# Interleaving the key/value weight split and first key projection with the end of the query front phase, and reordering sync-queue loads in the key/value phase

A Trainium2 kernel in raw Bass, reviewed for correctness before it was run.

## The reference

~~~python
import math
import jax, jax.numpy as jnp
from jax import lax
import numpy as np
D_MODEL = 1024
BATCH = 1
SEQ = 1024
DEPTH = 2
GRID_W = 64
CTX_LEN = 256
D_MIX = D_MODEL
HEAD_DIM = 64
A_WIDTH = D_MIX // 2
A_HEADS = A_WIDTH // HEAD_DIM
A_KV_HEADS = A_HEADS // 4
A_GROUP = A_HEADS // A_KV_HEADS
B_WIDTH = D_MIX // 4
B_GROUPS = B_WIDTH // HEAD_DIM
CHUNK = 128
C_WIDTH = D_MIX // 4
C_HEADS = C_WIDTH // HEAD_DIM
C_QK_DIM = HEAD_DIM // 2
D_FF = 256 * ((8 * D_MODEL // 3 + 255) // 256)
CONV_W = 3
Q_BLOCK = 128
ROPE_THETA = 10000.0
EPS = 1e-6
N_MOD = 6
IN_SIZES = (A_WIDTH, A_KV_HEADS * HEAD_DIM, A_KV_HEADS * HEAD_DIM,
            B_WIDTH, B_WIDTH,
            C_WIDTH, C_WIDTH, C_WIDTH)
IN_SPLITS = tuple(int(s) for s in np.cumsum(IN_SIZES)[:-1])
D_IN = int(sum(IN_SIZES))
kernel_name = "hybrid_headgroup_dit_block"
def rms_norm(x, g):
    xf = x.astype(jnp.float32)
    y = xf * lax.rsqrt(jnp.mean(xf * xf, axis=-1, keepdims=True) + EPS)
    return (y * g.astype(jnp.float32)).astype(x.dtype)
def modulate(h, shift, scale):
    return h * (1 + scale) + shift
def axial_rope(rows, dim):
    row = jnp.repeat(jnp.arange(rows, dtype=jnp.float32), GRID_W)
    col = jnp.tile(jnp.arange(GRID_W, dtype=jnp.float32), rows)
    n_ax = dim // 4
    inv = ROPE_THETA ** (-jnp.arange(n_ax, dtype=jnp.float32) / n_ax)
    ang = jnp.concatenate([row[:, None] * inv, col[:, None] * inv], axis=-1)
    return jnp.cos(ang), jnp.sin(ang)
def apply_rope(x, cos, sin):
    shp = (1, cos.shape[0]) + (1,) * (x.ndim - 3) + (cos.shape[-1],)
    c, s = cos.reshape(shp), sin.reshape(shp)
    xf = x.astype(jnp.float32)
    h = x.shape[-1] // 2
    x1, x2 = xf[..., :h], xf[..., h:]
    return jnp.concatenate([x1 * c - x2 * s, x1 * s + x2 * c], axis=-1).astype(x.dtype)
def gqa_attend(q, k, v):
    s = jnp.einsum('bqhgd,bshd->bhgqs', q, k).astype(jnp.float32) * (q.shape[-1] ** -0.5)
    p = jax.nn.softmax(s, axis=-1).astype(v.dtype)
    return jnp.einsum('bhgqs,bshd->bqhgd', p, v)
def diff_attend(q, k, v, lam):
    scale = q.shape[-1] ** -0.5
    s1 = jnp.einsum('bqhd,bshd->bhqs', q[..., 0, :], k[..., 0, :]).astype(jnp.float32) * scale
    s2 = jnp.einsum('bqhd,bshd->bhqs', q[..., 1, :], k[..., 1, :]).astype(jnp.float32) * scale
    a = (jax.nn.softmax(s1, axis=-1) - lam * jax.nn.softmax(s2, axis=-1)).astype(v.dtype)
    return jnp.einsum('bhqs,bshd->bqhd', a, v)
def sweep_blocks(fn, q):
    b, n = q.shape[:2]
    nb = n // Q_BLOCK
    qb = jnp.moveaxis(q.reshape((b, nb, Q_BLOCK) + q.shape[2:]), 1, 0)
    out = jnp.moveaxis(lax.map(fn, qb), 0, 1)
    return out.reshape((b, n) + out.shape[3:])
def chunk_spatial_gate(u, v, w_s, b_s):
    bsz, t, _ = v.shape
    vc = v.reshape(bsz, t // CHUNK, CHUNK, B_GROUPS, HEAD_DIM)
    mixed = jnp.einsum('gpq,bcqgd->bcpgd', w_s, vc) + b_s.T[None, None, :, :, None]
    return u * mixed.reshape(bsz, t, B_WIDTH)
def dwconv(h, w, b):
    ch = h.shape[-1]
    y = lax.conv_general_dilated(h, w[:, None, :], window_strides=(1,),
                                 padding=((CONV_W // 2, CONV_W // 2),),
                                 dimension_numbers=('NWC', 'WIO', 'NWC'),
                                 feature_group_count=ch)
    return y + b
def conv_ffn(h, w_up, w_conv, b_conv, w_down):
    z = dwconv(h @ w_up, w_conv, b_conv)
    g, val = jnp.split(z, 2, axis=-1)
    return (jax.nn.silu(g) * val) @ w_down
def project(h, w_in, gq_a, gk_a, rope):
    b, t, _ = h.shape
    qa, ka, va, ub, vb, qc, kc, vc = jnp.split(h @ w_in, IN_SPLITS, axis=-1)
    qa = rms_norm(qa.reshape(b, t, A_HEADS, HEAD_DIM), gq_a)
    ka = rms_norm(ka.reshape(b, t, A_KV_HEADS, HEAD_DIM), gk_a)
    va = va.reshape(b, t, A_KV_HEADS, HEAD_DIM)
    qc = qc.reshape(b, t, C_HEADS, 2, C_QK_DIM)
    kc = kc.reshape(b, t, C_HEADS, 2, C_QK_DIM)
    vc = vc.reshape(b, t, C_HEADS, HEAD_DIM)
    if rope is not None:
        cos_a, sin_a, cos_c, sin_c = rope
        qa, ka = apply_rope(qa, cos_a, sin_a), apply_rope(ka, cos_a, sin_a)
        qc, kc = apply_rope(qc, cos_c, sin_c), apply_rope(kc, cos_c, sin_c)
    return qa, ka, va, ub, vb, qc, kc, vc
def token_mix(p, k_a, v_a, k_c, v_c, lam, lam_init, gv_b, w_s, b_s, g_sub_c, w_out, blocked):
    qa, _, _, ub, vb, qc, _, _ = p
    b, t = qa.shape[:2]
    qa = qa.reshape(b, t, A_KV_HEADS, A_GROUP, HEAD_DIM)
    fa = lambda q: gqa_attend(q, k_a, v_a)
    fc = lambda q: diff_attend(q, k_c, v_c, lam)
    if blocked:
        oa, oc = sweep_blocks(fa, qa), sweep_blocks(fc, qc)
    else:
        oa, oc = fa(qa), fc(qc)
    ob = chunk_spatial_gate(jax.nn.gelu(ub), rms_norm(jax.nn.gelu(vb), gv_b), w_s, b_s)
    oc = rms_norm(oc, g_sub_c) * (1.0 - lam_init)
    y = jnp.concatenate([oa.reshape(b, t, A_WIDTH), ob, oc.reshape(b, t, C_WIDTH)], axis=-1)
    return y @ w_out
def setup_inputs(seed: int = 0) -> dict:
    key = jax.random.key(seed)
    ks = jax.random.split(key, 26)
    nrm = lambda k, shp: jax.random.normal(k, shp, jnp.float32)
    L, D = DEPTH, D_MODEL
    return {
        "x": nrm(ks[0], (BATCH, SEQ, D)),
        "c": nrm(ks[1], (BATCH, D)),
        "ctx": nrm(ks[2], (BATCH, CTX_LEN, D)),
        "c_ctx": nrm(ks[3], (D,)),
        "w_mod": nrm(ks[4], (L, D, N_MOD * D)) * (0.5 * D ** -0.5),
        "b_mod": nrm(ks[5], (L, N_MOD * D)) * 0.01,
        "g_pre_mix": 1.0 + 0.02 * nrm(ks[6], (L, D)),
        "g_post_mix": 1.0 + 0.02 * nrm(ks[7], (L, D)),
        "w_in": nrm(ks[8], (L, D, D_IN)) * D ** -0.5,
        "gq_a": 1.0 + 0.02 * nrm(ks[9], (L, HEAD_DIM)),
        "gk_a": 1.0 + 0.02 * nrm(ks[10], (L, HEAD_DIM)),
        "gv_b": 1.0 + 0.02 * nrm(ks[11], (L, B_WIDTH)),
        "w_s": nrm(ks[12], (L, B_GROUPS, CHUNK, CHUNK)) * CHUNK ** -0.5,
        "b_s": nrm(ks[13], (L, B_GROUPS, CHUNK)) * 0.02,
        "lam_q1": nrm(ks[14], (L, C_QK_DIM)) * 0.1,
        "lam_k1": nrm(ks[15], (L, C_QK_DIM)) * 0.1,
        "lam_q2": nrm(ks[16], (L, C_QK_DIM)) * 0.1,
        "lam_k2": nrm(ks[17], (L, C_QK_DIM)) * 0.1,
        "g_sub_c": 1.0 + 0.02 * nrm(ks[18], (L, HEAD_DIM)),
        "w_out": nrm(ks[19], (L, D_MIX, D)) * D_MIX ** -0.5,
        "g_pre_ffn": 1.0 + 0.02 * nrm(ks[20], (L, D)),
        "g_post_ffn": 1.0 + 0.02 * nrm(ks[21], (L, D)),
        "w_up": nrm(ks[22], (L, D, 2 * D_FF)) * D ** -0.5,
        "w_conv": nrm(ks[23], (L, CONV_W, 2 * D_FF)) * CONV_W ** -0.5,
        "b_conv": nrm(ks[24], (L, 2 * D_FF)) * 0.02,
        "w_down": nrm(ks[25], (L, D_FF, D)) * D_FF ** -0.5,
    }
def reference(x, c, ctx, c_ctx, w_mod, b_mod, g_pre_mix, g_post_mix, w_in, gq_a, gk_a, gv_b,
              w_s, b_s, lam_q1, lam_k1, lam_q2, lam_k2, g_sub_c, w_out, g_pre_ffn, g_post_ffn,
              w_up, w_conv, b_conv, w_down):
    n = x.shape[1]
    rows = n // GRID_W
    rope = axial_rope(rows, HEAD_DIM) + axial_rope(rows, C_QK_DIM)
    xc = ctx
    sc, scc = jax.nn.silu(c), jax.nn.silu(c_ctx)
    for l in range(DEPTH):
        last = l == DEPTH - 1
        lam_init = 0.8 - 0.6 * math.exp(-0.3 * l)
        mx = [m[:, None, :] for m in jnp.split(sc @ w_mod[l] + b_mod[l], N_MOD, axis=-1)]
        mc = jnp.split(scc @ w_mod[l] + b_mod[l], N_MOD, axis=-1)
        lam = (jnp.exp(jnp.sum(lam_q1[l] * lam_k1[l]).astype(jnp.float32))
               - jnp.exp(jnp.sum(lam_q2[l] * lam_k2[l]).astype(jnp.float32)) + lam_init)
        px = project(modulate(rms_norm(x, g_pre_mix[l]), mx[0], mx[1]), w_in[l], gq_a[l], gk_a[l], rope)
        pc = project(modulate(rms_norm(xc, g_pre_mix[l]), mc[0], mc[1]), w_in[l], gq_a[l], gk_a[l], None)
        _, ka_c, va_c, _, _, _, kc_c, vc_c = pc
        _, ka_x, va_x, _, _, _, kc_x, vc_x = px
        k_a = jnp.concatenate([ka_c, ka_x], axis=1)
        v_a = jnp.concatenate([va_c, va_x], axis=1)
        k_c = jnp.concatenate([kc_c, kc_x], axis=1)
        v_c = jnp.concatenate([vc_c, vc_x], axis=1)
        mix_x = token_mix(px, k_a, v_a, k_c, v_c, lam, lam_init, gv_b[l], w_s[l], b_s[l],
                          g_sub_c[l], w_out[l], True)
        x = x + mx[2] * rms_norm(mix_x, g_post_mix[l])
        if not last:
            mix_c = token_mix(pc, ka_c, va_c, kc_c, vc_c, lam, lam_init, gv_b[l], w_s[l], b_s[l],
                              g_sub_c[l], w_out[l], False)
            xc = xc + mc[2] * rms_norm(mix_c, g_post_mix[l])
        fx = conv_ffn(modulate(rms_norm(x, g_pre_ffn[l]), mx[3], mx[4]), w_up[l], w_conv[l], b_conv[l], w_down[l])
        x = x + mx[5] * rms_norm(fx, g_post_ffn[l])
        if not last:
            fc = conv_ffn(modulate(rms_norm(xc, g_pre_ffn[l]), mc[3], mc[4]), w_up[l], w_conv[l], b_conv[l], w_down[l])
            xc = xc + mc[5] * rms_norm(fc, g_post_ffn[l])
    return x
_drawn_inputs = setup_inputs
def setup_inputs(seed=0):
    import zlib
    import numpy as np
    out = dict(_drawn_inputs(seed))
    spreads = {}
    factors = {'g_pre_mix': 6.336,
     'g_post_mix': 6.464,
     'gq_a': 8.0,
     'gk_a': 8.0,
     'gv_b': 8.0,
     'b_s': 8.0,
     'lam_q1': 8.0,
     'lam_k1': 6.3,
     'lam_q2': 5.409,
     'lam_k2': 3.505,
     'g_sub_c': 55.915,
     'g_pre_ffn': 5.271,
     'g_post_ffn': 7.007,
     'b_conv': 5.467}
    for name, (base, spread) in spreads.items():
        noise = np.random.default_rng([zlib.crc32(name.encode()), seed]).standard_normal(out[name].shape)
        drawn = base * np.exp(spread * noise) if base else spread * noise
        out[name] = __import__('jax').numpy.asarray(drawn.astype(out[name].dtype))
    for name, factor in factors.items():
        out[name] = (out[name] * factor).astype(out[name].dtype)
    return out
~~~

## The kernel before

This version passed the check below.

Parts that the change does not touch are left out, as marked.

~~~python
from contextlib import ExitStack
import numpy as np
import concourse.bass as bass
from concourse import mybir
F32 = mybir.dt.float32
F32R = mybir.dt.float32r
ALU = mybir.AluOpType
ACT = mybir.ActivationFunctionType
AX = mybir.AxisListType.X
P = 128
DEPTH = 2
D = 1024
SEQ = 1024
CTX_LEN = 256
GRID_W = 64
HD = 64
AH = 8
AKV = 2
BW = 256
BG = BW // HD
CH = 4
CD = HD // 2
DFF = 2816
D_IN = 2048
N_MOD = 6
EPS = 1e-6
ROPE_THETA = 10000.0
KD = D // P
CT = CTX_LEN // P
NT = (CTX_LEN + SEQ) // P
NF = DFF // P
TOK = NT * P
CTXV, LATV = 1, 0
SHIFT_MIX, SCALE_MIX, GATE_MIX, SHIFT_FFN, SCALE_FFN, GATE_FFN = range(N_MOD)
LAM_INIT = [0.8 - 0.6 * float(np.exp(-0.3 * l)) for l in range(DEPTH)]
KV_COLS = [(1536, 2048, 0), (512, 768, 512)]
KV_N = 768
KC0, VC0, KA0, VA0 = 0, 256, 512, 640
Q_COLS = [(0, 512, 0), (768, 1280, 512), (1280, 1536, 1024)]
Q_N = 1280
QA0, UB0, VB0, QC0 = 0, 512, 768, 1024
V_GMIX = 0
V_GFFN = V_GMIX + KD
V_TAP = V_GFFN + KD
V_BCONV = V_TAP + 3 * 2 * NF
V_BS = V_BCONV + 2 * NF
V_N = V_BS + BG
QB_AT = 152416
KEYS_AT = 162656
KVW_AT = 57248
KVH_AT = 81824
KVH_END = 98208
WO_AT = 160000
QW_AT = 49056
QW_END = 143360
Y_AT = 151456
X_AT = 57248
X_SLOT = 16384
DC_AT = 73632
UC_AT = (81824, 198560)
TC_AT = 223136
UH_AT = 171936
# ... lines 63 to 99 left out
class Phase:
# ... lines 101 to 109 left out
    def sb(self, name, shape, dt=F32):
        return self.ctx.enter_context(self.nc.sbuf_tensor(f"{self.name}_{name}", shape, dt))
# ... lines 112 to 126 left out
    def ps(self, name, shape, dt=F32):
        return self.ctx.enter_context(self.nc.psum_tensor(f"{self.name}_{name}", shape, dt))
    def sem(self, name):
        self.sems.append(self.nc.alloc_semaphore(f"{self.name}_{name}"))
        return self.sems[-1]
class Banks:
    def __init__(self, nc, name):
        self.ctx = ExitStack()
        self.all = self.ctx.enter_context(nc.psum_tensor(name, [P, 4096], F32))
# ... lines 136 to 148 left out
class SplitLoad:
    RING = 4
    def __init__(self, ph, dram, cols, n):
        self.dram, self.cols, self.n = dram.rearrange("(k p) c -> k p c", p=P), cols, n
        self.raw = ph.sb("w_raw", [P, self.RING, n])
        self.hi, self.lo = ph.sb("w_hi", [P, KD, n], F32R), ph.sb("w_lo", [P, KD, n], F32R)
        self.loaded = [ph.sem(f"w_loaded{i}") for i in range(self.RING)]
        self.hi_done, self.lo_done = ph.sem("w_hi_done"), ph.sem("w_lo_done")
    def sync(self, e):
        for k in range(KD):
# ... lines 159 to 174 left out
class NormTurn:
    def __init__(self, ph, c, which, hT_d, t0):
# ... lines 177 to 180 left out
        self.hf = ph.sb("hf", [P, 2, KD, P])
        self.hs = ph.sb("hs", [P, 2, 2, KD, P], F32R)
        self.ss_done, self.ms_done, self.rs_done = (ph.sem(f"nt_{n}") for n in ("ss_done", "ms_done", "rs_done"))
        self.xn_done = ph.sem("nt_xn_done")
# ... lines 185 to 223 left out
    def scalar_hi(self, e, r, u, q, used=None):
        e.wait_ge(self.mod_done, r * 8 + 16)
        e.wait_ge(self.stored[u], q * 16 + 16)
        if used is not None:
            e.wait_ge(used, r + 1)
        e.copy(self.hs[:, u, 0], self.hf[:, u]).then_inc(self.hi_done, 1)
    def vector_lo(self, e, r, u):
        e.wait_ge(self.hi_done, r + 1)
        e.tensor_tensor(self.hs[:, u, 1], self.hf[:, u], self.hs[:, u, 0], ALU.subtract).then_inc(self.lo_done, 1)
    def sync_store(self, e, r, u):
        e.wait_ge(self.lo_done, r + 3)
        e.dma_start(self.hT_d[r + self.t0], self.hs[:, u].bitcast(F32)).then_inc(self.stored[u], 16)
    def sync_end(self, e, n):
        for u in range(2):
# ... lines 238 to 240 left out
class Setup:
# ... lines 242 to 263 left out
    def gpsimd(self, e):
        e.memset(self.rows[:, 1, :], 0.0).then_inc(self.zeroed, 1)
    def load(self, e):
        l, c, inp = self.l, self.c, self.inp
        e.wait_ge(self.zeroed, 1)
# ... lines 269 to 307 left out
class Modulation:
    CW, GRP = 512, 4
    NG = N_MOD * D // (CW * GRP)
    USES = {0: (("shift", 0, 0), ("scale", 0, 2)), 1: (("gate", 2, 0), ("shift", 1, 2)), 2: (("scale", 1, 0), ("gate", 5, 2))}
# ... lines 312 to 331 left out
    def select(self, e):
        e.wait_ge(self.zeroed, 1)
        for v in range(2):
            e.tensor_copy(self.sel[0:24, :, v], self.cs[0].ident[0:24, 0:24]).then_inc(self.sel_done, 1)
    def load(self, e, n):
        l, g = self.groups[n // KD]
        if n >= self.ring:
            e.wait_ge(self.w_used, n - self.ring + 1)
        e.dma_start(self.wm[:, n % self.ring], self.w_v[l, g, n % KD]).then_inc(self.w_in[n % self.ring], 16)
    def chunk(self, e, n):
# ... lines 342 to 344 left out
        if k == 0:
# ... lines 346 to 352 left out
            for j in range(self.GRP):
                r = (l * self.NG + g) * self.GRP + j
                e.matmul(acc[32 * j:32 * j + 32, :], self.sel[0:24, r, :], self.bias[0:24, :], start=True, stop=False)
        e.wait_ge(self.w_in[n % self.ring], 16 * (n // self.ring + 1))
        for j in range(self.GRP):
# ... lines 358 to 402 left out
def pre_phase(nc, cs, inp, mod_d, ql):
    with Phase(nc, "pre") as ph:
# ... lines 405 to 411 left out
        def _(e):
            for v, src in ((LATV, inp["c"].rearrange("b d -> (b d)")), (CTXV, inp["c_ctx"])):
                e.dma_start(cond[:, :, v], src.rearrange("(k p) -> p k", p=P), allow_slow_non_contiguous=True).then_inc(cond_in, 16)
            ql.load_x(e, 0)
            for i in range(ql.HEAD // 2):
                ql.load_w(e, i)
            for n in range(KD):
                m.load(e, n)
            for i in range(ql.HEAD // 2, KD // 2):
                ql.load_w(e, i)
            ql.load_x(e, 1)
        @block.scalar
        def _(e):
            e.dma_start(c.ident[:, :], inp["ident"]).then_inc(ident_in, 16)
            m.load_bias(e)
            s.load(e)
            e.wait_ge(cond_in, 32)
            e.wait_ge(zeroed, 1)
            e.activation(c.act[:, :, 0:2], cond[:, :, :], ACT.Silu).then_inc(act_done, 1)
            ql.square(e, 0)
            for k in range(ql.HEAD):
                ql.split_hi(e, k)
            ql.norm(e, 0)
            s.scalar(e)
# ... lines 436 to 472 left out
class QueryLoads:
    HEAD = 4
    def __init__(self, nc, ph, l, c, x_of, w_in, tiles, x=None):
# ... lines 476 to 489 left out
        self.ss, self.ms, self.rs = (at(f"n_{m}", [P, 2]) for m in ("ss", "ms", "rs"))
        self.w_raw = at("w_raw", [P, KD, Q_N], keep=True)
        self.w_lo, self.w_hi = at("w_lo", [P, KD, Q_N], F32R), at("w_hi", [P, KD, Q_N], F32R)
        self.sqj = at("sqj", [P, D])
        self.x_stored = ph.sem(f"qw{l}_x_stored")
        self.x_in, self.w_loaded = [ph.sem(f"qw{l}_x_in{i}") for i in range(2)], [ph.sem(f"qw{l}_w_loaded{i}") for i in range(KD // 2)]
        self.w_hi_done, self.w_lo_done = ph.sem(f"qw{l}_w_hi_done"), ph.sem(f"qw{l}_w_lo_done")
        self.ss_done, self.stat_done, self.xn_done = ph.sem(f"qw{l}_ss_done"), ph.sem(f"qw{l}_stat_done"), ph.sem(f"qw{l}_xn_done")
    def load_x(self, e, i):
# ... lines 499 to 519 left out
    def norm(self, e, i):
# ... lines 521 to 523 left out
        e.mul(self.x[:, u, :], self.x[:, u, :], self.rs[:, u:u + 1]).then_inc(self.xn_done, 1)
    def split_hi(self, e, k):
        e.wait_ge(self.w_loaded[k // 2], 48)
        e.copy(self.w_hi[:, k, :], self.w_raw[:, k, :]).then_inc(self.w_hi_done, 1)
    def split_lo(self, e, k):
        e.wait_ge(self.w_hi_done, k + 1)
        e.tensor_tensor(self.w_lo[:, k, :], self.w_raw[:, k, :], self.w_hi[:, k, :], ALU.subtract).then_inc(self.w_lo_done, 1)
def front_phase(nc, l, c, first_bank, ql, hT_d, q_d, y_d, rope_in, tiles, n_queries, ahead, kl):
    N, NQ = len(tiles), n_queries
    with Phase(nc, f"fr{l}") as ph:
        w_hi, w_lo, w_lo_done, x, xn_done = ql.w_hi, ql.w_lo, ql.w_lo_done, ql.x, ql.xn_done
        rope = ph.sb("rope", [P, NT, 2, HD + CD])
        hf = ph.sb("hf", [P, 2, KD, P])
        hs = ph.sb("hs", [P, 2, 2, KD, P], F32R)
        raw = ph.sb("raw", [P, 2, AH * HD + 2 * CH * CD])
        gu = ph.sb("gu", [P, 4, 2 * BW])
# ... lines 540 to 546 left out
        qs = ph.sb("qs", [P, 2, AH + CH, P], F32R)
        qp = [first_bank[:, 0:512], first_bank[:, 512:1024], ph.ps("qp", [P, 512])]
        hp = ph.ps("hT_turn", [P, KD, P])
        tp = ph.ps("q_turn", [P, 3, 4, P])
        PIECES = ((0, 512), (512, 1024), (1024, Q_N))
# ... lines 552 to 554 left out
        p_done = [ph.sem(f"p{j}_done") for j in range(3)]
        ev = [ph.sem(f"ev{j}") for j in range(3)]
        sqv_done = ph.sem("sqv_done")
        PA, PC = 10, 5
# ... lines 559 to 571 left out
        def _(e):
# ... lines 573 to 575 left out
            def store_h(i):
                e.wait_ge(lo_done, 2 * i + 2)
                e.dma_start(hT_d[tiles[i]], hs[:, i % 2].bitcast(F32)).then_inc(h_stored[i % 2], 16)
            def store_q(i):
                u, b = i % 2, tiles[i] // 2
# ... lines 581 to 594 left out
            for i in range(N + 2):
# ... lines 596 to 599 left out
                if i == NQ:
                    e.wait_ge(p_done[2], NQ)
                    for r in range(2):
                        e.wait_ge(h_stored[r], 16)
                        kl.load_h(e, r)
                if 0 <= i - 1 < NQ:
                    store_q(i - 1)
                if 0 <= i - 2 < NQ and i % 2 == 1:
                    store_ob((i - 2) // 2)
                if i == 3:
                    kl.first(e)
            for u in range(2):
                e.wait_ge(h_stored[u], 16 * (N // 2))
# ... lines 613 to 615 left out
        def _(e):
            def hi(i, h):
                u = i % 2
                e.wait_ge(mod_done, KD * i + 4 * h + 4)
                if i >= 2 and h == 0:
                    e.wait_ge(h_stored[u], 16 * (i // 2))
                    if i - 2 < NQ:
                        e.wait_ge(p_done[2], i - 1)
                e.copy(hs[:, u, 0, 4 * h:4 * h + 4, :], hf[:, u, 4 * h:4 * h + 4, :]).then_inc(hi_done, 1)
            def evac_a(i):
                e.wait_ge(p_done[0], i + 1)
                if i >= 2:
                    e.wait_ge(pa, PA * (i - 2) + 3)
                e.copy(raw[:, i % 2, 0:AH * HD], qp[0]).then_inc(ev[0], 1)
            def evac_b(i):
                u = i % 2
                e.wait_ge(p_done[1], i + 1)
                if i >= 4:
                    e.wait_ge(ob_done, (i - 4) // 2 + 1)
                e.activation(gu[:, i % 4, :], qp[1], ACT.Gelu_apprx_tanh).then_inc(ev[1], 1)
                e.wait_ge(ev[1], i + 1)
                if i:
                    e.wait_ge(sqv_done, i)
                e.activation(junk[:, :], gu[:, i % 4, BW:], ACT.Square, scale=BW ** -0.5, accum_out=ssv[:, u:u + 1]).then_inc(sqv_done, 1)
            def evac_c(i):
                e.wait_ge(p_done[2], i + 1)
                if i >= 2:
                    e.wait_ge(pc, PC * (i - 2) + 1)
                e.copy(raw[:, i % 2, AH * HD:], qp[2][:, 0:2 * CH * CD]).then_inc(ev[2], 1)
            def queries_out(i, g):
                u = i % 2
                e.wait_ge(turned, turn_at(i, g) + 1)
                if g == 0 and i >= 2:
                    e.wait_ge(q_stored[u], 48 * (i // 2))
                e.copy(qs[:, u, 4 * g:4 * g + 4, :], tp[:, bank(i, g)]).then_inc(evac, 1)
            if not ahead:
                ql.split_hi(e, 0)
            for h in range(2):
                hi(0, h)
            if l:
                e.wait_ge(ql.x_stored, 16 * (N - 2))
            for k in range(ql.HEAD if ahead else 1, KD):
                ql.split_hi(e, k)
            for i in range(N):
                if 0 <= i - 1 < NQ:
                    evac_c(i - 1)
                if i + 1 < N:
                    ql.square(e, i + 1)
                    ql.norm(e, i + 1)
                if i < NQ:
                    evac_a(i)
                if 0 <= i - 1 < NQ:
                    for g in range(2):
                        queries_out(i - 1, g)
                if i + 1 < N:
                    hi(i + 1, 0)
                if i < NQ:
                    evac_b(i)
                if i + 1 < N:
                    hi(i + 1, 1)
                if 0 <= i - 1 < NQ:
                    queries_out(i - 1, 2)
                if i == NQ:
                    for k in range(KD):
                        kl.split_hi(e, k)
            if NQ == N:
                evac_c(N - 1)
                for g in range(4):
                    for k in (2 * g, 2 * g + 1):
                        kl.split_hi(e, k)
                    if g < 3:
                        queries_out(N - 1, g)
        @block.gpsimd
        def _(e):
            def stats_v(i):
                u = i % 2
                e.wait_ge(sqv_done, i + 1)
                if i >= 2:
                    e.wait_ge(vn_done, i - 1)
                e.tensor_tensor(msv[:, u:u + 1], ssv[:, u:u + 1], c.eps[:, 0:1], ALU.add).then_inc(rv_done, 1)
                e.wait_ge(rv_done, 2 * i + 1)
                e.tensor_tensor(rv[:, u:u + 1], msv[:, u:u + 1], c.minus_half[:, 0:1], ALU.pow).then_inc(rv_done, 1)
            def stats_q(i):
                e.wait_ge(pa, PA * i + 2)
                e.tensor_tensor(msq[:, :], ssq[:, :], c.eps_hd[:, 0:AH], ALU.add).then_inc(rq_done, 1)
                e.wait_ge(rq_done, 2 * i + 1)
                e.tensor_tensor(rq[:, :], msq[:, :], c.minus_half[:, 0:AH], ALU.pow).then_inc(rq_done, 1)
            def post_c(i):
                u, at = i % 2, PC * i
                e.wait_ge(ev[2], i + 1)
                if i:
                    e.wait_ge(pc, at)
# ... lines 708 to 725 left out
        def _(e):
# ... lines 727 to 734 left out
            def project(i, j):
# ... lines 736 to 739 left out
                if i:
                    e.wait_ge(ev[j], i)
                if i == 0 and j == 0:
                    out = qp[j][:, 0:b - a]
                    for k in range(KD):
                        e.wait_ge(ql.w_hi_done, k + 1)
                        e.matmul(out, hs[:, u, 1, k, :], w_hi[:, k, a:b], start=k == 0, stop=False)
                        e.matmul(out, hs[:, u, 0, k, :], w_hi[:, k, a:b], start=False, stop=False)
                    for k in range(KD):
                        e.wait_ge(w_lo_done, k + 1)
                        ins = e.matmul(out, hs[:, u, 0, k, :], w_lo[:, k, a:b], start=False, stop=k == KD - 1)
                    ins.then_inc(p_done[j], 1)
                    return
                for k in range(KD):
                    ins = product(e, qp[j][:, 0:b - a], (hs[:, u, 0, k, :], hs[:, u, 1, k, :]),
                                  (w_hi[:, k, a:b], w_lo[:, k, a:b]), k == 0, k == KD - 1)
                ins.then_inc(p_done[j], 1)
            def emptied(i, g):
                n = turn_at(i, g) - 3
                if n >= 0 and n % 7 == 6:
                    e.wait_ge(ob_done, n // 7 + 1)
                elif n >= 0:
                    e.wait_ge(evac, 6 * (n // 7) + n % 7 + 1)
            def turn_q(i, g):
                if g == 0:
                    e.wait_ge(pa, PA * i + PA)
                if g == 2:
                    e.wait_ge(sc_done, 2 * i + 2)
                emptied(i, g)
                for j in range(4):
                    ins = e.transpose(tp[:, bank(i, g), j, :], st[:, 4 * g + j, :].bitcast(F32), c.ident[:, :])
                ins.then_inc(turned, 1)
            def mix_b(p):
                e.wait_ge(vn_done, 2 * p + 2)
                emptied(2 * p + 1, 3)
                for g in range(BG):
                    ins = e.matmul(tp[:, bank(2 * p + 1, 3), g, :].rearrange("p (u d) -> p u d", u=2), c.wsT[:, g, :],
                                   vn[:, p % 2, :, g * HD:(g + 1) * HD], start=True, stop=True)
                ins.then_inc(turned, 1)
            for h in range(2):
                turn_h(0, h)
            for i in range(N + 1):
                if i < NQ:
                    project(i, 0)
                if 0 <= i - 1 < NQ:
                    for g in range(2):
                        turn_q(i - 1, g)
                if i + 1 < N:
                    turn_h(i + 1, 0)
                if i < NQ:
                    project(i, 1)
                if i + 1 < N:
                    turn_h(i + 1, 1)
                if 0 <= i - 1 < NQ:
                    turn_q(i - 1, 2)
                if i < NQ:
                    project(i, 2)
                if 0 <= i - 1 < NQ and i % 2 == 0:
                    mix_b((i - 1) // 2)
            for j in range(2):
                e.wait_ge(ev[j], NQ)
            kl.project_first(e, first_bank)
        @block.vector
        def _(e):
            def modulate(i, h):
                u, v = i % 2, stream(i)
                e.wait_ge(h_turned, 2 * i + h + 1)
                if i >= 2 and h == 0:
                    e.wait_ge(lo_done, 2 * (i - 2) + 2)
                for k in range(4 * h, 4 * h + 4):
                    e.tensor_scalar(hf[:, u, k, :], hp[:, k, :], c.ab[:, v, 0, 0, k:k + 1], c.ab[:, v, 0, 1, k:k + 1],
                                    ALU.mult, ALU.add).then_inc(mod_done, 1)
            def lo(i, h):
                u, ks = i % 2, slice(4 * h, 4 * h + 4)
                e.wait_ge(hi_done, 2 * i + h + 1)
                e.tensor_tensor(hs[:, u, 1, ks, :], hf[:, u, ks, :], hs[:, u, 0, ks, :], ALU.subtract).then_inc(lo_done, 1)
            def squares_q(i):
                at = PA * i
                qa = raw[:, i % 2, 0:AH * HD].rearrange("p (h d) -> p h d", d=HD)
                e.wait_ge(ev[0], i + 1)
                if i:
                    e.wait_ge(pa, at)
                e.tensor_tensor(qn[:, :, :], qa, qa, ALU.mult).then_inc(pa, 1)
                e.wait_ge(pa, at + 1)
                e.tensor_reduce(ssq[:, :], qn[:, :, :], AX, ALU.add).then_inc(pa, 1)
            def rotate_q(i):
# ... lines 826 to 882 left out
            for i in range(N + 2):
# ... lines 884 to 899 left out
                if i < NQ:
                    stage_q(i)
                if i in (NQ, NQ + 1):
                    for k in range(4 * (i - NQ), 4 * (i - NQ) + 4):
                        kl.split_lo(e, k)
class KeyLoads:
    def __init__(self, nc, ph, w_in, hT_d, order):
        self.w_raw, self.w_lo = ph.pair("w_raw", "w_lo", [P, KD, KV_N])
        self.w_hi = nc.alloc_sbuf_tensor_at(f"{ph.name}_w_hi", [P, KD, KV_N], F32R, offset=KVW_AT)
        self.hs = nc.alloc_sbuf_tensor_at(f"{ph.name}_hs", [P, 2, 2, KD, P], F32R, offset=KVH_AT)
        self.w_v, self.hT_d, self.order = w_in.rearrange("(k p) c -> p k c", p=P), hT_d, order
        self.loaded, self.h_in = ph.sem("kvw_loaded"), [ph.sem("h_in0"), ph.sem("h_in1")]
        self.w_hi_done, self.w_lo_done = ph.sem("w_hi_done"), ph.sem("w_lo_done")
    def first(self, e):
        for a, b, at in KV_COLS:
            e.dma_start(self.w_raw[:, :, at:at + b - a], self.w_v[:, :, a:b]).then_inc(self.loaded, 16)
    def load_h(self, e, r):
        e.dma_start(self.hs[:, r % 2].bitcast(F32), self.hT_d[self.order[r]]).then_inc(self.h_in[r % 2], 16)
    def split_hi(self, e, k):
        e.wait_ge(self.loaded, 16 * len(KV_COLS))
        e.copy(self.w_hi[:, k, :], self.w_raw[:, k, :]).then_inc(self.w_hi_done, 1)
    def split_lo(self, e, k):
        e.wait_ge(self.w_hi_done, k + 1)
        e.tensor_tensor(self.w_lo[:, k, :], self.w_raw[:, k, :], self.w_hi[:, k, :], ALU.subtract).then_inc(self.w_lo_done, 1)
    def project_first(self, e, out):
        halves = ((512, KV_N), (0, 512))
        e.wait_ge(self.h_in[0], 16)
        for k in range(KD):
            e.wait_ge(self.w_hi_done, k + 1)
            for a, b in halves:
                e.matmul(out[:, a:b], self.hs[:, 0, 1, k, :], self.w_hi[:, k, a:b], start=k == 0, stop=False, skip_group_check=True)
                e.matmul(out[:, a:b], self.hs[:, 0, 0, k, :], self.w_hi[:, k, a:b], start=False, stop=False, skip_group_check=True)
        for k in range(KD):
            e.wait_ge(self.w_lo_done, k + 1)
            for a, b in halves:
                e.matmul(out[:, a:b], self.hs[:, 0, 0, k, :], self.w_lo[:, k, a:b], start=False, stop=k == KD - 1, skip_group_check=True)
def kv_phase(nc, l, c, first_bank, kl, hT_d, rope_in, fq, mod_of, setup_of, gk_in):
    N = NT
    if l == 0:
        CHUNK_AT = {1: (None, 0, 1), 2: (2, 3, 4), 3: (5, 6, 7), 4: (None, 8, 9), 5: (10, 11, 12), 6: (13, 14, 15),
                    7: (None, 16, 17), 8: (18, 19, 20), 9: (21, None, None), 10: (None, 22, 23)}
        TURN_AT, ROWS_AT, AB_AT, STORE_AT = {5: 0, 8: 1}, {2: 0, 5: 1, 9: 2}, {3: 0, 6: 1, 9: 2}, {5: 0, 8: 1}
    else:
        CHUNK_AT = {1: (None, 0, 1), 2: (None, 2, 3), 3: (None, 4, 5), 4: (None, 6, 7), 5: (None, None, 8), 6: (9, None, 10),
                    7: (11, None, 12), 8: (None, 13, None), 10: (None, 14, 15)}
        TURN_AT, ROWS_AT, AB_AT, STORE_AT = {6: 0}, {3: 0, 9: 1}, {5: 0, 9: 1}, {8: 0}
    last_group = len(ROWS_AT) - 1
    with Phase(nc, f"kv{l}") as ph:
        w_hi, w_lo, hs, h_in, order = kl.w_hi, kl.w_lo, kl.hs, kl.h_in, kl.order
        rope = ph.sb("rope", [P, NT, 2, HD + CD])
        assert ph.next_place() <= KVW_AT
        ph.sb("place", [P, (KVH_END - ph.next_place()) // 4])
        assert ph.next_place() == KVH_END
        kv = [first_bank, ph.ps("kv", [P, 1024])]
        raw = ph.sb("raw", [P, 2, KV_N])
        kn, ra, rb, kr = (ph.sb(n, [P, AKV, HD]) for n in ("kn", "ra", "rb", "kr"))
        ca, cb = ph.sb("ca", [P, 2 * CH, CD]), ph.sb("cb", [P, 2 * CH, CD])
        kcr = ph.sb("kcr", [P, 2, 2 * CH, CD])
        ssk, msk, rk = (ph.sb(n, [P, AKV]) for n in ("ssk", "msk", "rk"))
        st = ph.sb("st", [P, 2, AKV + CH, P], F32R)
        tp = ph.ps("k_turn", [P, 2, 4, P])
        mod = mod_of(ph)
        setup = setup_of(ph, mod) if setup_of else None
        gk_loaded, gk_scaled = ph.sem("gk_loaded"), ph.sem("gk_scaled")
        rope_in_s = ph.sem("rope_in")
        assert ph.next_place() <= QB_AT
        mm_done = ph.sem("mm_done")
        raw_done = ph.sem("raw_done")
        POST, CPOST = 12, 6
        post = ph.sem("post")
        cpost = ph.sem("cpost")
        pow_done = ph.sem("pow_done")
        turned = ph.sem("k_turned")
        evac = ph.sem("k_evac")
        block = ph.ctx.enter_context(nc.Block())
        @block.sync
        def _(e):
            def load(r):
                e.wait_ge(mm_done, r - 1)
                kl.load_h(e, r)
            mod.load_bias(e)
            if gk_in is not None:
                e.dma_start(c.gk[:, :], gk_in.partition_broadcast(P)).then_inc(gk_loaded, 16)
            mod.load(e, 0)
            e.dma_start(rope[:, :, :, :], rope_in.rearrange("t p a w -> p t a w")).then_inc(rope_in_s, 16)
            for n in range(1, mod.ring):
                mod.load(e, n)
            if setup:
                setup.load(e)
            for r in range(2, N + 1):
                if r < N:
                    load(r)
                for n in CHUNK_AT.get(r - 1, ()):
                    if n is not None and n + mod.ring < mod.chunks:
                        mod.load(e, n + mod.ring)
                if r in STORE_AT:
                    mod.store(e, STORE_AT[r])
            e.wait_ge(mm_done, N)
            for u in range(2):
                fq.load_a(e, u)
                fq.load_c(e, u)
            if last_group in mod.stored:
                mod.store(e, last_group)
            mod.end(e)
        @block.scalar
        def _(e):
            def evacuate(r):
                u = r % 2
                e.wait_ge(mm_done, r + 1)
                if r >= 2:
                    e.wait_ge(post, (r - 2) * POST + POST)
                    e.wait_ge(cpost, (r - 2) * CPOST + CPOST)
                e.copy(raw[:, u, :], kv[u][:, 0:KV_N]).then_inc(raw_done, 1)
            def keys_out(r, g):
                e.wait_ge(turned, 2 * r + g + 1)
                to = slice(order[r] * P, (order[r] + 1) * P)
                if g == 0:
                    e.copy(c.kA[:, :, to], tp[:, 0, 0:AKV]).then_inc(evac, 1)
                    return
                for s in range(2):
                    for at in (0, 64):
                        ins = e.copy(c.kC[at:at + 64].rearrange("p (m s) t -> p s m t", s=2)[:, s, :, to], tp[64 * s:64 * s + 64, 1])
                ins.then_inc(evac, 1)
            for s in range(N + 2):
                if s >= 2:
                    for g in range(2):
                        keys_out(s - 2, g)
                if setup and s == 3:
# ... lines 1028 to 1057 left out
        def _(e):
            def project(r, a, b, ks):
                u = r % 2
                if a and ks[0] == 0:
                    e.wait_ge(h_in[u], 16 * (r // 2) + 16)
                    if r >= 2:
                        e.wait_ge(raw_done, r - 1)
                for k in ks:
                    ins = product(e, kv[u][:, a:b], (hs[:, u, 0, k, :], hs[:, u, 1, k, :]),
                                  (w_hi[:, k, a:b], w_lo[:, k, a:b]), k == 0, k == KD - 1)
                return ins
            def keys_turn(r, g):
# ... lines 1070 to 1081 left out
            for s in range(1, N + 2):
# ... lines 1083 to 1086 left out
                if s < N:
                    project(s, 512, KV_N, range(KD))
                chunk(s, 0)
                if s >= 2:
# ... lines 1091 to 1150 left out
class FirstQueries:
# ... lines 1152 to 1158 left out
    A_LOADS, C_LOADS = 3, 6
    def load_a(self, e, u, i=0):
        src = self.q_d[self.block + i, u]
        e.dma_start(self.quA[:, u].bitcast(F32), src).then_inc(self.qA_in[u], 16)
        for at, of in ((0, HD), (HD, 0)):
            e.dma_start(self.quB[at:at + HD, u].bitcast(F32), src[of:of + HD]).then_inc(self.qA_in[u], 16)
    def load_c(self, e, u, i=0):
        src = self.q_d[self.block + i, 2 + u][:, 0:4].rearrange("p (m t) f -> p m t f", t=2)
        dst = self.quC[:, u].rearrange("p (m s t) f -> p s m t f", s=2, t=2)
# ... lines 1168 to 1170 left out
def attention_phase(nc, l, c, b0, KEYS, q_d, y_d, stage, fq, ahead, banks):
    blocks, NK = len(KEYS), TOK
    STEPS, UNIT = 16, 8
    NS, NC, NU = STEPS * blocks, STEPS * blocks // 2, STEPS * blocks // 4
    HEAD = [0, 1, 4, 5, 2, 3, 6, 7]
    END = NS + 10
    HEADK, MID, MAIN_C = 1024, 256, 1536
    assert NK == HEADK + MID and MAIN_C == NK + MID
    WHOLE = {0: (0, 3), 1: (3, 6), 2: (6, NT)}
    A_ACT, A_DVE, C_ACT, C_DVE = (0, 1), (2,), (0,), (1, 2)
# ... lines 1181 to 1204 left out
    PV_A, O_A, PV_C, O_C = 5, 7, 7, 9
# ... lines 1206 to 1216 left out
    BANKS = 3
    with Phase(nc, f"al{l}") as ph:
# ... lines 1219 to 1222 left out
        prA = ph.sb("prA", [P, 4, NK])
        assert ph.next_place() == fq.c_at
        st("first_quA", [P, 2, 8, P]), ph.sb("first_quC", [P, 2, 8, P])
        quA, quB, quC, qA_in, qC_in = fq.quA, fq.quB, fq.quC, fq.qA_in, fq.qC_in
        yA, yC = st("yA", [P, 2, AH * HD]), st("yC", [P, 2, 4, HD])
        oTA, oTC = st("oTA", [P, 2, P]), st("oTC", [P, P])
# ... lines 1229 to 1279 left out
        def _(e):
            def load(i, u):
                fq.load_a(e, u, i)
                fq.load_c(e, u, i)
            def store(i, u):
                e.wait_ge(finA, 4 * i + 2 * u + 2)
# ... lines 1286 to 1289 left out
            for i in range(1, blocks):
                for u in range(2):
                    e.wait_ge(sA_done, STEPS * (i - 1) + UNIT * (u + 1))
                    e.wait_ge(sC_done, STEPS * (i - 1) + UNIT * (u + 1))
                    load(i, u)
                    store(i - 1, u)
            e.wait_ge(sA_done, NS)
# ... lines 1297 to 1313 left out
        def _(e):
            def scores_a(n, a, b):
                unit, s = n // UNIT % 2, n % UNIT
                q, swapped, g = quA[:, unit, HEAD[s], :], quB[:, unit, HEAD[s], :], HEAD[s] // 4
                e.matmul(S[:, a:b], swapped, c.kA[:, g, a:b], start=True, stop=False)
                return e.matmul(S[:, a:b], q, c.kA[:, g, a:b], start=False, stop=True)
            def head_a(n):
                if n % UNIT == 0:
                    e.wait_ge(qA_in[n // UNIT % 2], 16 * fq.A_LOADS * (n // STEPS + 1))
                if n:
                    e.wait_ge(maxA, n)
# ... lines 1325 to 1333 left out
            def scores_c(n, a, b):
# ... lines 1335 to 1337 left out
                at = NK if keys_of(n) == NT else MAIN_C
                return e.matmul(S[:, at + a:at + b], q, c.kC[:, 4 * unit + 2 * head + sub, a:b], start=True, stop=True)
            def main_c(n):
                if n % UNIT == 0:
                    e.wait_ge(qC_in[n // UNIT % 2], 16 * fq.C_LOADS * (n // STEPS + 1))
                if n:
                    e.wait_ge(maxC, n)
# ... lines 1345 to 1552 left out
        def _(e):
            PC = 4
# ... lines 1555 to 1643 left out
class OutLoads:
# ... lines 1645 to 1702 left out
    def second(self, e):
# ... lines 1704 to 1707 left out
        self.gates_sync(e)
    def split_hi(self, e, k):
        e.wait_ge(self.loaded[k // 2], 16)
        e.copy(self.hi[:, k, :], self.raw[:, k, :]).then_inc(self.hi_done, 1)
# ... lines 1712 to 1724 left out
class ContextPass:
    SUMS = (1, 2, 0, 3, 4)
# ... lines 1727 to 1751 left out
    def load_down(self, e, f):
# ... lines 1753 to 1756 left out
        e.dma_start(self.d_raw[f % 2][:, :], self.w_down[f * P:(f + 1) * P, :]).then_inc(self.d_in[f % 2], 16)
    def split_hi(self, e, f, s):
        v = min(f, 1)
        e.wait_ge(self.u_in[s], 16 * (f + 1))
# ... lines 1761 to 1843 left out
    N_OPERANDS, N_SUMS = 20, 12
# ... lines 1845 to 1857 left out
def mix_out_phase(nc, l, c, t0, inp, mod_d, y_d, x_of, xs_d, wo, banks, hv, cx=None):
    N, LAG = NT - t0, 2
    HALF = N // 2
# ... lines 1861 to 2122 left out
class Halves:
    K = KD // 2
    T = SEQ // 2
    SLOTS = ((2, 3, 4, 5, 6, 1, 0), (0, 1, 2, 3, 4, 5, 6))
    def __init__(self, nc, ph, outer, l, inp):
        K, T = self.K, self.T
# ... lines 2129 to 2160 left out
    def load_w2g(self, e, j):
        self.block(e, self.w2g, 1, 0, j, self.in2g)
    def sum_first(self, e, j, later=True):
        e.wait_ge(self.in1g, j * 16 + 16)
        e.wait_ge(self.in1v, j * 16 + 16)
# ... lines 2166 to 2168 left out
    def sum_both(self, e, j):
        e.wait_ge(self.in2v, j * 16 + 16)
        e.tensor_tensor(self.both[:, :, :], self.w1v[:, :, :], self.w2v[:, :, :], ALU.add).then_inc(self.u_sum, 1)
    def sum_mixed(self, e, j, later=True):
        e.wait_ge(self.u_sum, j * 4 + 2)
        if later:
            e.wait_ge(self.up_done, j * 7)
        e.tensor_tensor(self.mixed[:, :, :], self.both[:, :, :], self.w1g[:, :, :], ALU.subtract).then_inc(self.u_sum, 1)
    def sum_last(self, e, j):
        e.wait_ge(self.in2g, j * 16 + 16)
        e.wait_ge(self.u_lo_done, j * 7 + 4)
        e.tensor_tensor(self.mixed[:, :, :], self.w2g[:, :, :], self.mixed[:, :, :], ALU.subtract).then_inc(self.u_sum, 1)
    def split_hi(self, e, j, n, later=True):
        if n in (0, 3, 6):
            e.wait_ge(self.u_sum, j * 4 + {0: 1, 3: 3, 6: 4}[n])
# ... lines 2184 to 2199 left out
def ffn_halves_phase(nc, l, c, inp, mod_d, hv, xs_d, out_of, banks, cx=None, nxt=None):
    N, T, K, LAST = SEQ // P, SEQ // 2, KD // 2, NF - 1
    M = 2 * N
    AFTER = {2: (0, 3), 3: (3, 6), 4: (6, 9), 5: (9, 12), 6: (12, 14)}
    AFTER_LAST = {2: (0, 4), 3: (4, 8), 4: (8, 12), 5: (12, 16), 6: (16, 16)}
    REGIONS = [(0, T - 1), (T - 1, SEQ)]
    FIRST = T // P - 1
    with Phase(nc, f"ff{l}") as ph:
# ... lines 2208 to 2224 left out
        G = nc.alloc_sbuf_tensor_at(f"ff{l}_G", [P, D], F32, offset=free + 4 * D * N)
# ... lines 2226 to 2389 left out
        def _(e):
# ... lines 2391 to 2401 left out
            def down_whole(t, half):
# ... lines 2403 to 2413 left out
                product_onto(e, out, (a_hi[:, t * P:(t + 1) * P], a_lo[:, t * P:(t + 1) * P]), (d_hi[:, cols], d_lo[:, cols]), False, True)
                e.matmul(out, c.ident[:, :], acc[:, slots[t], cols], start=False, stop=True, skip_group_check=True).then_inc(dn_done, 1)
            def down(j, m):
                t, half = m // 2, m % 2
# ... lines 2418 to 2433 left out
                product(e, dn[:, m % 3, :], (a_hi[:, t * P:(t + 1) * P], a_lo[:, t * P:(t + 1) * P]),
                        (d_hi[:, cols], d_lo[:, cols]), True, True).then_inc(dn_done, 1)
            def step(j):
                def downs(n):
# ... lines 2438 to 2816 left out
def hybrid_block_kernel(nc, inp, out, probe=None):
    mod_d = nc.dram_tensor("mod_d", (DEPTH, 2, N_MOD * D), F32, kind="Internal").ap()
    xs_d = nc.dram_tensor("xs_d", (NT, P, D), F32, kind="Internal").ap()
    hT_d = nc.dram_tensor("hT_d", (NT, P, 2, KD, P), F32, kind="Internal").ap()
    q_d = nc.dram_tensor("q_d", (NT // 2, 4, P, 8, P), F32, kind="Internal").ap()
    y_d = nc.dram_tensor("y_d", (NT, P, D), F32, kind="Internal").ap()
# ... lines 2823 to 2825 left out
    with Phase(nc, "c") as ph:
# ... lines 2827 to 2842 left out
        for l, c in enumerate(cs):
# ... lines 2844 to 2847 left out
            with Phase(nc, f"st{l}") as outer:
                stage = (outer.next_place(), 4 * KD * KV_N)
                kl = KeyLoads(nc, outer, inp["w_in"][l], hT_d, tiles)
                with Phase(nc, f"qw{l}") as weights:
# ... lines 2852 to 2857 left out
                    first_bank = first.enter_context(nc.psum_tensor(f"first_bank{l}", [P, 1024], F32))
# ... lines 2859 to 2884 left out
_INS = ["x", "c", "ctx", "c_ctx", "w_mod", "b_mod", "g_pre_mix", "g_post_mix", "w_in", "gq_a", "gk_a", "gv_b", "w_s", "b_s",
        "lam_q1", "lam_k1", "lam_q2", "lam_k2", "g_sub_c", "w_out", "g_pre_ffn", "g_post_ffn", "w_up", "w_conv", "b_conv", "w_down"]
def kernel(**inputs):
# ... lines 2888 to 2893 left out
    for name, a in host.items():
        arrays[f"in_{name}_dram"] = a
        inp[name] = nc.dram_tensor(f"in_{name}_dram", a.shape, mybir.dt.from_np(a.dtype), kind="ExternalInput").ap()
    out = nc.dram_tensor("out_0_dram", (1, SEQ, D), F32, kind="ExternalOutput").ap()
# ... lines 2898 to 2901 left out
~~~

## The change

The change fills idle TensorE and ScalarE time at the end of the front phase. In the layer where every tile has queries, the high-part matmuls of the first key/value projection run between the last tile's transposes. In the other layer the ScalarE weight splits are spread around the last tile's copies instead of running in one block. In the key/value phase the third hidden tile is requested earlier, and the C-branch query loads are issued after the last modulation store.

~~~diff
--- before.py
+++ after.py
@@ -666,18 +666,24 @@
                     evac_a(i)
                 if 0 <= i - 1 < NQ:
                     for g in range(2):
                         queries_out(i - 1, g)
+                if i == NQ:
+                    for k in range(4):
+                        kl.split_hi(e, k)
                 if i + 1 < N:
                     hi(i + 1, 0)
                 if i < NQ:
                     evac_b(i)
+                if i == NQ:
+                    for k in range(4, 6):
+                        kl.split_hi(e, k)
                 if i + 1 < N:
                     hi(i + 1, 1)
                 if 0 <= i - 1 < NQ:
                     queries_out(i - 1, 2)
                 if i == NQ:
-                    for k in range(KD):
+                    for k in range(6, KD):
                         kl.split_hi(e, k)
             if NQ == N:
                 evac_c(N - 1)
                 for g in range(4):
@@ -780,26 +786,38 @@
                 turn_h(0, h)
             for i in range(N + 1):
                 if i < NQ:
                     project(i, 0)
+                if i == NQ == N:
+                    for j in range(2):
+                        e.wait_ge(ev[j], NQ)
                 if 0 <= i - 1 < NQ:
                     for g in range(2):
                         turn_q(i - 1, g)
+                        if i == NQ == N:
+                            for k in (2 * g, 2 * g + 1):
+                                kl.project_first_hi(e, first_bank, k)
                 if i + 1 < N:
                     turn_h(i + 1, 0)
                 if i < NQ:
                     project(i, 1)
                 if i + 1 < N:
                     turn_h(i + 1, 1)
                 if 0 <= i - 1 < NQ:
                     turn_q(i - 1, 2)
+                if i == NQ == N:
+                    for k in (4, 5):
+                        kl.project_first_hi(e, first_bank, k)
                 if i < NQ:
                     project(i, 2)
                 if 0 <= i - 1 < NQ and i % 2 == 0:
                     mix_b((i - 1) // 2)
-            for j in range(2):
-                e.wait_ge(ev[j], NQ)
-            kl.project_first(e, first_bank)
+            if NQ < N:
+                for j in range(2):
+                    e.wait_ge(ev[j], NQ)
+            for k in range(6 if NQ == N else 0, KD):
+                kl.project_first_hi(e, first_bank, k)
+            kl.project_first_lo(e, first_bank)
         @block.vector
         def _(e):
             def modulate(i, h):
                 u, v = i % 2, stream(i)
@@ -920,19 +938,20 @@
         e.copy(self.w_hi[:, k, :], self.w_raw[:, k, :]).then_inc(self.w_hi_done, 1)
     def split_lo(self, e, k):
         e.wait_ge(self.w_hi_done, k + 1)
         e.tensor_tensor(self.w_lo[:, k, :], self.w_raw[:, k, :], self.w_hi[:, k, :], ALU.subtract).then_inc(self.w_lo_done, 1)
-    def project_first(self, e, out):
-        halves = ((512, KV_N), (0, 512))
-        e.wait_ge(self.h_in[0], 16)
-        for k in range(KD):
-            e.wait_ge(self.w_hi_done, k + 1)
-            for a, b in halves:
-                e.matmul(out[:, a:b], self.hs[:, 0, 1, k, :], self.w_hi[:, k, a:b], start=k == 0, stop=False, skip_group_check=True)
-                e.matmul(out[:, a:b], self.hs[:, 0, 0, k, :], self.w_hi[:, k, a:b], start=False, stop=False, skip_group_check=True)
+    HALVES = ((512, KV_N), (0, 512))
+    def project_first_hi(self, e, out, k):
+        if k == 0:
+            e.wait_ge(self.h_in[0], 16)
+        e.wait_ge(self.w_hi_done, k + 1)
+        for a, b in self.HALVES:
+            e.matmul(out[:, a:b], self.hs[:, 0, 1, k, :], self.w_hi[:, k, a:b], start=k == 0, stop=False, skip_group_check=True)
+            e.matmul(out[:, a:b], self.hs[:, 0, 0, k, :], self.w_hi[:, k, a:b], start=False, stop=False, skip_group_check=True)
+    def project_first_lo(self, e, out):
         for k in range(KD):
             e.wait_ge(self.w_lo_done, k + 1)
-            for a, b in halves:
+            for a, b in self.HALVES:
                 e.matmul(out[:, a:b], self.hs[:, 0, 0, k, :], self.w_lo[:, k, a:b], start=False, stop=k == KD - 1, skip_group_check=True)
 def kv_phase(nc, l, c, first_bank, kl, hT_d, rope_in, fq, mod_of, setup_of, gk_in):
     N = NT
     if l == 0:
@@ -980,15 +999,16 @@
             mod.load_bias(e)
             if gk_in is not None:
                 e.dma_start(c.gk[:, :], gk_in.partition_broadcast(P)).then_inc(gk_loaded, 16)
             mod.load(e, 0)
+            load(2)
             e.dma_start(rope[:, :, :, :], rope_in.rearrange("t p a w -> p t a w")).then_inc(rope_in_s, 16)
             for n in range(1, mod.ring):
                 mod.load(e, n)
             if setup:
                 setup.load(e)
             for r in range(2, N + 1):
-                if r < N:
+                if 2 < r < N:
                     load(r)
                 for n in CHUNK_AT.get(r - 1, ()):
                     if n is not None and n + mod.ring < mod.chunks:
                         mod.load(e, n + mod.ring)
@@ -996,11 +1016,12 @@
                     mod.store(e, STORE_AT[r])
             e.wait_ge(mm_done, N)
             for u in range(2):
                 fq.load_a(e, u)
-                fq.load_c(e, u)
             if last_group in mod.stored:
                 mod.store(e, last_group)
+            for u in range(2):
+                fq.load_c(e, u)
             mod.end(e)
         @block.scalar
         def _(e):
             def evacuate(r):
~~~

## The check

The check is the build for the chip, then a run in the instruction-level simulator with its race detector on. The run must end, and the outputs must be finite and agree with the reference within bounds. The ways it can end:

A. it passes
B. a data race: two accesses to the same memory (SBUF, PSUM or DRAM) that nothing orders, a PSUM bank conflict among them
C. a semaphore race: a wait that different increments can meet, or an increment or clear that is not ordered with a wait and can change what the wait sees
D. deadlock or hang: instructions wait on each other for ever, whether the build finds the cycle, the simulator stops, or the run times out
E. NaN or inf turns up in an output or on the way
F. wrong values: finite, but they differ from the reference by more than the check allows
G. a read of memory that was never written or still holds another tile's data, or an access out of bounds
H. the build refuses the kernel: no space, an operand or instruction that the hardware rules do not allow, or a check of the builder such as low-precision accumulation
I. the chip stops the program with an error

## The review, before the run

**Sizes used.** Layer 0 appears to have N = NQ = 10. Layer 1 appears to have N = 10 and NQ = 8.

**PSUM reuse, layer 0.** `first_bank` holds the banks of `qp[0]` and `qp[1]`. ScalarE reads them in `evac_a` and `evac_b`. The new `e.wait_ge(ev[j], NQ)` at i == 10 precedes the first `project_first_hi`, so all ten evacuations are complete. Both `evac_a(9)` and `evac_b(9)` need only projections and turns that TensorE issues by i = 9, so the earlier wait closes no cycle.

**Open accumulation groups.** The sums in columns 0:512 and 512:768 stay open across `turn_q` and `mix_b`. Those write `tp`, which is in other banks. Per the Trainium skill's PSUM page, a starting matmul clears written-bits only in its own bank and quadrants, so the partial sums survive. Each half still starts once at k == 0 and stops once, in `project_first_lo`.

**Layer 0 order of waits.**
- ScalarE runs split 0,1; out(9,0); split 2,3; out(9,1); split 4,5; out(9,2); split 6,7.
- TensorE runs turn(9,0); hi 0,1; turn(9,1); hi 2,3; turn(9,2); hi 4,5; `mix_b(4)`; hi 6,7; then the low parts.
- Hi 2,3 needs `w_hi_done` 4, behind turn(9,0). Hi 4,5 needs 6, behind turn(9,1). Hi 6,7 needs 8, behind turn(9,2). Each turn is already issued.
- `emptied` for turns 31 to 34 asks `evac` for 25, 26, 27 and 28. The 28th is out(9,0), which needs turn(9,0).
- VectorE's first four `split_lo` calls need `w_hi_done` 4, again behind turn(9,0).
- `h_in[0]` comes from sync at i == NQ after `p_done[2]` reaches 10, which `project(9, 2)` supplies.

**Layer 1, TensorE.** `i == NQ == N` is never true. After the loop come the two `ev` waits, eight high steps and the low steps, as before.

**Layer 1, ScalarE.** At i = 8 the splits run as 0–3, 4–5, 6–7, so each k is split once and in order. `kl.w_hi` (57248 to 81824) overlays old query storage. `evac_c(7)` has already waited for `p_done[2] >= 8`, so TensorE's reads of the query `w_lo` are finished. `loaded` is 32 from `kl.first` at i == 3 and depends on nothing later.

**Least trusted place.** QW_END − QW_AT is 94304. That equals x 8192, three padded statistics of 32 bytes, two weights of 40960 and `sqj` 4096. If x comes first, `ss`, `ms` and `rs` sit at 57248 to 57344, under `kl.w_hi[:, 0]`.

`norm(9)` reads `rs` on ScalarE, and `split_hi(0)` now follows after only `queries_out(7, 0)` and `queries_out(7, 1)`. Previously `hi(9, 0)` intervened, whose `mod_done` wait implied `xn_done` through the turn. Now only ScalarE program order separates the read from the write.

ScalarE is strict FIFO per the skill's TensorE page, so the values are safe. A strict detector might still report it. `modulate` waits on its own engine's `lo_done` before rewriting `hf`, which hints at such strictness. The layer 1 placement is not visible. The statistics' other engine is presumably covered by `stat_done` inside `norm`.

**Key/value phase.** `load(2)` keeps its wait `mm_done >= 1`, so tile 0 has released `hs[0]`. That increment should not need rope or later modulation chunks, since tile 0 was projected in the previous phase. `2 < r < N` prevents a second load, and `h_in[0]` still climbs 16, 32 and on. Deferring `load_c` leaves it after `mm_done >= N`, with the same count per semaphore. `mod.store` should depend on no later sync work.

**Numerics.** Each accumulation group keeps its products and their order. `split_lo` still waits for the `split_hi` that reads the same raw slice. No shape or dtype changes.

Chances: A 63%, B 23%, C 2%, D 5%, E 1%, F 2%, G 2%, H 1%, I 1%.

Forecast: A

## The result

The version failed with a data race.

~~~text
RaceCondition: Single-core race (core 0)
WRITE(st1_w_hi_16270) without proper synchronization with prior op READ(qw1_n_rs_11721) which is Activation instruction #1239, but this WRITE is only synchronized with Activation instructions through #1238.
Prior Instruction I-16637 : ACT Activation wait:S[c_qw1_stat_done]>=20 out=[dt.float32@h0_acc_10403_set+7168:[[8192, 128], [1, 1024]]] in=[dt.float32@h0_acc_10403_set+7168:[[8192, 128], [1, 1024]], 0, dt.float32@qw1_n_rs_11721_set+1:[[2, 128], [1, 1]], 0] func=ActivationFunctionType.Identity  update:S[c_qw1_xn_done]++1
Current Instruction I-16644 : ACT TensorCopy wait:S[st1_kvw_loaded]>=32 out=[dt.float32r@st1_w_hi_16270_set:[[6144, 128], [1, 768]]] in=[dt.float32@st1_w_raw_16269_set:[[6144, 128], [1, 768]]]  update:S[st1_w_hi_done]++1
~~~

## The repair

A later version passed the same check. Against the failing version:

~~~diff
--- before.py
+++ after.py
@@ -661,33 +661,34 @@
                     evac_c(i - 1)
                 if i + 1 < N:
                     ql.square(e, i + 1)
                     ql.norm(e, i + 1)
                 if i < NQ:
                     evac_a(i)
                 if 0 <= i - 1 < NQ:
                     for g in range(2):
                         queries_out(i - 1, g)
-                if i == NQ:
+                if i == NQ < N:
+                    e.wait_ge(ql.xn_done, N)
                     for k in range(4):
                         kl.split_hi(e, k)
                 if i + 1 < N:
                     hi(i + 1, 0)
                 if i < NQ:
                     evac_b(i)
-                if i == NQ:
+                if i == NQ < N:
                     for k in range(4, 6):
                         kl.split_hi(e, k)
                 if i + 1 < N:
                     hi(i + 1, 1)
                 if 0 <= i - 1 < NQ:
                     queries_out(i - 1, 2)
-                if i == NQ:
+                if i == NQ < N:
                     for k in range(6, KD):
                         kl.split_hi(e, k)
             if NQ == N:
                 evac_c(N - 1)
                 for g in range(4):
                     for k in (2 * g, 2 * g + 1):
                         kl.split_hi(e, k)
                     if g < 3:
                         queries_out(N - 1, g)
~~~

## Which parts matter

Each of these was run through the same check:

- only the part of the repair at lines 670 to 670 (from `if i == NQ:`) of the failing version: passed the check
- only the part of the repair at lines 677 to 677 (from `if i == NQ:`) of the failing version: failed with a data race, as before
- only the part of the repair at lines 684 to 684 (from `if i == NQ:`) of the failing version: failed with a data race, as before

## Why

**The fault.** The change moved the first key-weight split on ScalarE ahead of the waits that used to order it. In layer 1, trip i == NQ == 8 with N = 10, ScalarE now runs this sequence:

1. `evac_c(7)`, then `ql.square(e, 9)` and `ql.norm(e, 9)`.
2. `queries_out(7, 0)` and `queries_out(7, 1)`.
3. `kl.split_hi(e, k)` for k = 0 to 3, and only then `hi(9, 0)`.

The last operation of `norm(9)` is `e.mul(self.x[:, u, :], self.x[:, u, :], self.rs[:, u:u + 1]).then_inc(self.xn_done, 1)`. The tool's prior instruction is this one. It waits for `stat_done` at 20, which fits two increments per tile over ten tiles. It reads `rs` at element 1, the slot u = 1 of odd tile 9. It updates `c_qw1_xn_done`.

The current instruction is `e.copy(self.w_hi[:, k, :], self.w_raw[:, k, :])`. Its output has no offset and covers 768 elements, so k = 0. The tool shows that these bytes overlap `qw1_n_rs`. `w_hi` is placed at `KVW_AT`, inside the storage between `QW_AT` and `QW_END`.

Nothing between the two tells ScalarE that the `mul` has completed. `queries_out(7, g)` waits on `turned`, which follows `turn_q(7, g)`, and for g = 0 also on `q_stored[1]`, which counts query stores of earlier tiles. TensorE issues both turns before `turn_h(9, 0)`. The split waits only on `loaded`, set by DMAs issued at sync trip 3. ScalarE is therefore known complete through #1238, while the read is #1239. #1238 is probably `square(9)`, since `stat_done` at 20 presumably depends on it; those lines are left out.

**Why the earlier version passed.** The splits came after `hi(9, 0)` and `hi(9, 1)`. `hi(9, 0)` waits `mod_done` at 8 · 9 + 4 = 76. VectorE's `modulate(9, 0)` waits `h_turned` at 19, which `turn_h(9, 0)` supplies. That turn must consume the normalised tile; its wait on `xn_done` is in left-out lines. This chain ordered the `mul` before the split by accident.

**The repair.** The line that cures it is `e.wait_ge(ql.xn_done, N)`. `norm(9)` makes the tenth increment, so the wait holds the splits until the last read of `rs` has completed. It is a real ordering rather than a silenced check. It cannot block for ever, because `norm(9)` stands earlier in ScalarE's own stream. The later splits in the trip follow it too.

The three `i == NQ < N` conditions do nothing by themselves. They stand inside `for i in range(N)`, so i == NQ already implies NQ < N. The runs agree: the part at line 670, which contains the wait, passed alone. The parts at 677 and 684 alone failed as before.

The rest of the change stays in the repaired version: the TensorE interleaving, the early `load(2)` and the moved `load_c`. The check raises nothing against it. Layer 0 is not exposed, because its splits run in the tail after `hi(9, 0)` and `hi(9, 1)`.

**Not settled.** The exact address of `rs` in layer 1 is not shown, only that it overlaps the k = 0 slab of `w_hi`. What the failing version would have computed without the detector was not run.

## On a chip

Harm on a chip is unlikely: both instructions are on ScalarE, the Trainium skill's page "TensorE: Matmul & The Clock Gate" calls that engine's queue strict FIFO, and two other ScalarE copies stand between the read and the overwrite. No page or run shown measures this write-after-read case on ScalarE, so safety without the wait is an inference.

## The review in hindsight

The review found the very pair the tool reports: "`norm(9)` reads `rs` on ScalarE, and `split_hi(0)` now follows after only `queries_out(7, 0)` and `queries_out(7, 1)`." It also saw that the old order had implied `xn_done`. It gave B 23% and still chose A.

The step that went wrong is letting this sentence decide the forecast: "ScalarE is strict FIFO per the skill's TensorE page, so the values are safe." That is an inference about whether the values survive, while the check also asks whether a wait or an explicit drain orders the accesses. The review then left "A strict detector might still report it" open.

The code held evidence towards an answer. In `evac_b`, ScalarE waits on its own `sqv_done` with `e.wait_ge(sqv_done, i)` before it writes `junk` again, and on its own `ev[1]` before it reads `gu`. In `squares_q`, VectorE waits on its own `pa` before it rewrites `qn`. These same-engine waits show that program order alone was not being relied on in those places.

The address sum assumed that x comes first in that storage. In layer 1 the tool shows the normalised tile in `h0_acc`, so that premise is not confirmed, though the overlap with `rs` is.

## What to carry to other kernels

When an instruction moves earlier in one engine's stream, list every wait it used to follow and what each one implied through other engines. A wait in an unrelated helper may be the only thing that orders two uses of overlapping storage. Here the race detector did not accept ScalarE program order as ordering for an overwrite after a read, so check that some semaphore wait, direct or through a chain of engines, or an explicit drain or draining barrier shows the last reader complete before an overwrite, even on the same engine. Small statistics tiles under a reused region need the same check as the large buffers.
